# A change to a kernel

A Trainium2 kernel in Tile. Each change is traced through the code before it is run; then its result is given, and at the end why.

## The inputs

From the reference program:

~~~python
D_MODEL = 1024
BATCH = 1
SEQ = 2048
DEPTH = 1
CHUNK = 64
A_LEFT_CHUNKS = 8
A_BAND = (A_LEFT_CHUNKS + 1) * CHUNK
HEAD_DIM = 64
MIX_WIDTH = D_MODEL
A_HEADS = 8
A_WIDTH = A_HEADS * HEAD_DIM
B_HEADS = 4
B_WIDTH = B_HEADS * 2 * HEAD_DIM
A_MAX_REL = 128
A_REL_SIZE = 2 * A_MAX_REL + 1
T5_BUCKETS = 32
T5_MAX_DIST = 128
D_FF = 2816
CONV_WIDTH = 3
Q_BLOCK = 128
RMS_EPS = 1e-6
IN_COLS = 3 * A_WIDTH + 3 * B_WIDTH
kernel_name = "hybrid_chunked_diff_convffn_trunk"
_drawn_inputs = setup_inputs
def setup_inputs(seed: int = 0) -> dict:
    key = jax.random.key(seed)
    ks = jax.random.split(key, 20)
    f32 = jnp.float32
    nrm = lambda k, shape, scale: (jax.random.normal(k, shape, f32) * scale)
    return {
        "x": nrm(ks[0], (BATCH, SEQ, D_MODEL), 1.0),
        "attn_norm_g": 1.0 + nrm(ks[1], (DEPTH, D_MODEL), 0.02),
        "w_in": nrm(ks[2], (DEPTH, D_MODEL, IN_COLS), D_MODEL ** -0.5),
        "a_rel_bias": nrm(ks[3], (DEPTH, A_HEADS, A_REL_SIZE), 0.2),
        "t5_bias": nrm(ks[4], (T5_BUCKETS, 2 * B_HEADS), 0.2),
        "lambda_q1": nrm(ks[5], (DEPTH, HEAD_DIM), 0.1),
        "lambda_k1": nrm(ks[6], (DEPTH, HEAD_DIM), 0.1),
        "lambda_q2": nrm(ks[7], (DEPTH, HEAD_DIM), 0.1),
        "lambda_k2": nrm(ks[8], (DEPTH, HEAD_DIM), 0.1),
        "subln_g": 1.0 + nrm(ks[9], (DEPTH, 2 * HEAD_DIM), 0.02),
        "w_out": nrm(ks[10], (DEPTH, MIX_WIDTH, D_MODEL), MIX_WIDTH ** -0.5),
        "ffn_norm_g": 1.0 + nrm(ks[11], (DEPTH, D_MODEL), 0.02),
        "w_up": nrm(ks[12], (DEPTH, D_MODEL, 2 * D_FF), D_MODEL ** -0.5),
        "conv_w": nrm(ks[13], (DEPTH, CONV_WIDTH, 2 * D_FF), CONV_WIDTH ** -0.5),
        "conv_b": nrm(ks[14], (DEPTH, 2 * D_FF), 0.02),
        "w_down": nrm(ks[15], (DEPTH, D_FF, D_MODEL), D_FF ** -0.5),
        "final_norm_g": 1.0 + nrm(ks[16], (D_MODEL,), 0.02),
    }
def setup_inputs(seed=0):
    import zlib
    import numpy as np
    out = dict(_drawn_inputs(seed))
    spreads = {}
    factors = {'a_rel_bias': 6.279,
     'lambda_q1': 8.0,
     'lambda_k2': 2.745,
     'subln_g': 4.618,
     'ffn_norm_g': 4.076,
     'conv_b': 4.297,
     'final_norm_g': 2.86}
    for name, (base, spread) in spreads.items():
        noise = np.random.default_rng([zlib.crc32(name.encode()), seed]).standard_normal(out[name].shape)
        drawn = base * np.exp(spread * noise) if base else spread * noise
        out[name] = __import__('jax').numpy.asarray(drawn.astype(out[name].dtype))
    for name, factor in factors.items():
        out[name] = (out[name] * factor).astype(out[name].dtype)
    return out
~~~

## The kernel

This version passes the check below. Parts that the changes do not touch are left out, as marked.

~~~python
from contextlib import ExitStack
import concourse.bass as bass
import concourse.tile as tile
from concourse import bass_isa, mybir
from concourse.masks import make_identity
from concourse._compat import with_exitstack
F16 = mybir.dt.float16
F32 = mybir.dt.float32
I32 = mybir.dt.int32
BF16 = mybir.dt.bfloat16
AF = mybir.ActivationFunctionType
ALU = mybir.AluOpType
AX = mybir.AxisListType
PSUM = bass.MemoryType.PSUM
DRAM = bass.MemoryType.DRAM
P = 128
S = 2048
D = 1024
NC = D // P
NT = S // P
TG = 512
NG = S // TG
DFF = 2816
NB = DFF // P
EPS = 1e-6
NEG = -1.0e38
BIG = -3.0e38
# ... lines 28 to 33 stand in the diff
WF = False
PT = lambda tg, t: tg < 4
YB = 3
WQ = (2,)
LASTK = 3
MB = 3
T0 = 5
T1 = 10
AT = 0
XP = lambda tg, t: tg > 0
QS = 2.0 ** -19
LN14 = 9.704060527839234
AP = (0,)
BP = lambda i, g: g == 1 and i % 2 == 1
# ... lines 48 to 55 left out
NK = NB // 2
K1S = 9
TERMS = ((0, 0), (0, 1), (1, 0))
# ... lines 59 to 77 left out
):
    nc = tc.nc
    V, A = nc.vector, nc.scalar
    const = ctx.enter_context(tc.tile_pool(name="const", bufs=1))
    tiny = ctx.enter_context(tc.tile_pool(name="tiny", bufs=3))
# ... lines 83 to 94 left out
    def rsqrt(dst, ss, n, scale, eps, mul):
        w = tiny.tile([P, 4], F32, name="rs_v", bufs=4)[:, :n]
        y = tiny.tile([P, 4], F32, name="rs_y", bufs=4)[:, :n]
        a = tiny.tile([P, 4], F32, name="rs_a", bufs=4)[:, :n]
        k = 0.5 / (mul * mul)
        V.tensor_scalar(w, ss, scale * k, eps * k, ALU.mult, ALU.add)
        V.tensor_scalar(y.bitcast(I32), w.bitcast(I32), 1, None, ALU.logical_shift_right)
        V.tensor_scalar(y.bitcast(I32), y.bitcast(I32), -1.0, float(0x5F3759DF - 2 ** 22 - 2 ** 31), ALU.mult, ALU.add)
        for it in range(3):
            if n == 1:
                V.scalar_tensor_tensor(a, y, w, y, ALU.mult, ALU.mult)
            else:
                V.tensor_tensor(a, y, y, ALU.mult)
                V.tensor_tensor(a, a, w, ALU.mult)
            V.scalar_tensor_tensor(dst if it == 2 else y, a, 1.5, y, ALU.subtract, ALU.mult)
    def split(hi, lo, src, scale):
        A.activation(hi, src, AF.Copy, scale=scale)
        V.scalar_tensor_tensor(lo, src, scale, hi, ALU.mult, ALU.subtract)
# ... lines 113 to 117 left out
    def row_squares(raw, gmax, junk):
        ss = tiny.tile([P, 1], F32, name="ws_ss")
        A.activation(junk, raw, AF.Square, scale=gmax, accum_out=ss)
# ... lines 121 to 125 left out
    def scale_of(total, f, top, least):
        E = tiny.tile([P, 1], F32, name="ws_E", bufs=8)
        root_floor(E, total, least)
        RE = tiny.tile([P, 1], F32, name="ws_RE", bufs=8)
# ... lines 130 to 133 left out
    def norm_scale(r, src, junk):
        ss = tiny.tile([P, 1], F32, name="ss")
        A.activation(junk, src, AF.Square, accum_out=ss)
# ... lines 137 to 140 left out
    V.tensor_reduce(gam, ga, AX.X, ALU.max, apply_absolute_value=True)
# ... lines 142 to 153 left out
    nlam = const.tile([P, 1], F32, name="nlam")
    lnk = const.tile([P, 1], F32, name="lnk")
# ... lines 156 to 158 left out
    def wd_factor(kb, m):
        V.tensor_reduce(m[:, 0:1], m, AX.X, ALU.max)
        pow2_floor(pw[:, kb:kb + 1], m[:, 0:1], 2.0 ** -60)
        wds[kb] = tiny.tile([P, 1], F32, name="wd_sc", bufs=2)
        V.reciprocal(wds[kb], pw[:, kb:kb + 1])
        V.tensor_scalar(wds[kb], wds[kb], 2.0 ** 12, None, ALU.mult)
    hT = []
    repf = rep.rearrange("h a b -> h (a b)")
    with ExitStack() as at:
        kv = at.enter_context(tc.tile_pool(name="kv", bufs=8))
        sb = at.enter_context(tc.tile_pool(name="sb", bufs=2))
        wpool = at.enter_context(tc.tile_pool(name="wpool", bufs=1))
        gran = at.enter_context(tc.tile_pool(name="gran", bufs=8))
        ps_mm = at.enter_context(tc.tile_pool(name="ps_mm", bufs=MB, space=PSUM))
        ps_s = at.enter_context(tc.tile_pool(name="ps_s", bufs=7 - MB, space=PSUM))
        ps_o = at.enter_context(tc.tile_pool(name="ps_o", bufs=1, space=PSUM))
        o_bank, o_n = ps_o.tile([P, 4, P], F32, name="o"), [0]
        def bank_a():
            return ps_mm.tile([P, P], F32, name="am", tag="mm")
        def o_tile():
            o_n[0] += 1
            return o_bank[:, o_n[0] % 4]
        def granule(name, n=1024, dt=F32):
            shape = [P, n] if dt == F32 else [P, 2, n]
            return gran.tile(shape, dt, name=name, tag="S", bufs=8)
# ... lines 184 to 191 left out
        def fetch_x(i):
            xt = granule("xt")
            nc.sync.dma_start(xt, x[i * P:(i + 1) * P, :])
            return xt
        def make_h(tg, xts=None):
            h = hpool.tile([P, 2, NC, TG], F16, name="h")
            hT.append(h)
            for t in range(4):
                xt = xts[t] if xts else fetch_x(tg * 4 + t)
# ... lines 201 to 217 left out
        def make_lambda():
# ... lines 219 to 238 left out
            E = tiny.tile([P, 1], F32, name="lamE", tag="nsc", bufs=3)
            V.tensor_tensor(E, nlam, lam, ALU.max)
            V.tensor_scalar(E, E, float(S), 1.0, ALU.mult, ALU.add)
            V.tensor_scalar(E.bitcast(I32), E.bitcast(I32), 23, None, ALU.logical_shift_right)
            V.tensor_scalar(lnk, E.bitcast(I32), -127.0 - 14.0, -LN14 / 14.0, ALU.add, ALU.mult)
        def replicate(h0, rows):
            nc.gpsimd.dma_start(prof[h0:h0 + 8], rows)
            nc.gpsimd.dma_start(rep[h0:h0 + 8].rearrange("h p j -> p h j"),
                                prof[h0:h0 + 8].unsqueeze(0).to_broadcast([P, 8, PROF]))
        def make_profiles():
            rr = sb.tile([8, 257], F32, name="rr", tag="PT", bufs=3)
            nc.gpsimd.dma_start(rr, rel_rev)
            pa = sb.tile([8, PROF], F32, name="pa", tag="HL", bufs=2)
            V.tensor_copy(pa[:, 0:127], rr[:, 0:1].to_broadcast([8, 127]))
            V.tensor_copy(pa[:, 127:PROF], rr[:, 0:256])
            replicate(0, pa)
        def make_profiles_b():
            t5 = sb.tile([8, 32], F32, name="t5", tag="PT", bufs=3)
            nc.gpsimd.dma_start(t5, t5_t)
            pb = sb.tile([8, PROF], F32, name="pb", tag="HL", bufs=2)
            for j0, j1, k in T5_RUNS:
                V.tensor_copy(pb[:, j0:j1], t5[:, k:k + 1].to_broadcast([8, j1 - j0]))
            replicate(8, pb)
        def fetch_w(p, j):
            base = p * P if p < 4 else 1536 + (p - 4) * P
# ... lines 264 to 274 stand in the diff
                    V.tensor_scalar(raw[:, c], raw[:, c], gs[:, c:c + 1], None, ALU.mult)
                A.activation(hl[:, 0], raw, AF.Copy)
                V.tensor_tensor(hl[:, 1], raw, hl[:, 0], ALU.subtract)
            else:
                nc.gpsimd.tensor_tensor(raw, raw, gs.unsqueeze(2).to_broadcast([P, NC, P]), ALU.mult)
                A.activation(hl[:, 0], raw, AF.Copy)
                nc.gpsimd.tensor_tensor(hl[:, 1], raw, hl[:, 0], ALU.subtract)
            w["hl"][j], w["E"][j] = hl, (E, RE)
        def load_bias(w, p):
            (Eq, REq), (Ek, REk), (Ev, _) = (w["E"][j] for j in range(3))
            sc = tiny.tile([P, 1], F32, name="sc", bufs=3)
            V.tensor_scalar(sc, Eq, Ek, 2.0 ** -11, ALU.mult, ALU.mult)
            nsc = tiny.tile([P, 1], F32, name="nsc", bufs=3)
            V.tensor_scalar(nsc, sc, -1.0, None, ALU.mult)
            isc = tiny.tile([P, 1], F32, name="isc", bufs=3)
            V.tensor_scalar(isc, REq, REk, 2.0 ** 11, ALU.mult, ALU.mult)
            w["sc"], w["nsc"] = sc, nsc
            near = kv.tile([P, 2, 256], F32, name="near", bufs=2)
            h0 = 2 * p
            nc.sync.dma_start(
                near, repf[h0:h0 + 2, 127:127 + P * (PROF - 1)]
                .rearrange("h (p m) -> p h m", m=PROF - 1)[:, :, 0:256])
            A.activation(near, near, AF.Copy, scale=isc)
            if p < 4:
                V.tensor_scalar(fac[:, p:p + 1], Ev, 2.0 ** -4, None, ALU.mult)
                far = kv.tile([P, 2, 384], F32, name="far", bufs=1)
                V.tensor_copy(far, near[:, :, 0:1].to_broadcast([P, 2, 384]))
                V.memset(far[64:128, :, 0:64], NEG)
                w["far"] = far
            else:
                u = tiny.tile([P, 1], F32, name="u", bufs=3)
                V.tensor_scalar(u, Ev, 2.0 ** -4, None, ALU.mult)
# ... lines 307 to 348 stand in the diff
                nc.tensor.matmul(ps[hd], lhsT=qs[a:b, hd, 1, qc], rhs=ks[a:b, hd, kc], start=False, stop=True)
        ORDER = [4, 5, 0, 6, 1, 7, 2, 3]
        oTl = {}
        def store_oT(c, tg, osb):
            hl = sb.tile([P, 2, TG], F16, name="ohl", bufs=1)
            src = osb.rearrange("p a b -> p (a b)")
            A.activation(hl[:, 0], src, AF.Copy)
            V.tensor_tensor(hl[:, 1], src, hl[:, 0], ALU.subtract)
            last = c == ORDER[-1]
            st = kv.tile([P, 2, 4, P], F16, name="ost_l", tag="vs") if last else \
                sb.tile([P, 2, 4, P], F16, name="ost", bufs=1)
            nc.sync.dma_start_transpose(st.rearrange("p a t q -> p (a t) q"), hl.rearrange("p a b -> p (a b)"))
            if last:
                oTl[tg] = st
                return
            nc.sync.dma_start(oTd[tg, :, :, ORDER.index(c)], st)
# ... lines 365 to 482 stand in the diff
            for c in range(NC):
                raw = wpool.tile([P, D], F32, name="woraw", tag="wraw", bufs=2)
                nc.sync.dma_start(raw, w_out[c * P:(c + 1) * P, :])
                A.activation(raw, raw, AF.Square, accum_out=wam[:, c:c + 1])
        def scan_wd():
            m = tiny.tile([P, 4], F32, name="wd_m", bufs=2)[:, :2]
            for b in range(2):
                raw = wpool.tile([P, D], F32, name="wdfirst", tag="wraw", bufs=2)
                nc.sync.dma_start(raw, w_down[b * P:(b + 1) * P, :])
                V.tensor_reduce(m[:, b:b + 1], raw, AX.X, ALU.max, apply_absolute_value=True)
            wd_factor(0, m)
        def load_wo():
            ss = tiny.tile([P, 1], F32, name="ws_ss")
            V.tensor_tensor(wam, wam, fac, ALU.mult)
            V.tensor_tensor(wam, wam, fac, ALU.mult)
            V.tensor_reduce(ss, wam, AX.X, ALU.add)
            E, RE, gs = scale_of(all_rows(ss, bank_a), fac, 2.0 ** 13, 2.0 ** -120)
            iv = const.tile([P, 1], F32, name="oinv")
            V.tensor_scalar(iv, E, 2.0 ** -13, None, ALU.mult)
            oinv.append(iv)
            for c in range(NC):
                if c % 4 == 0:
                    hl = hpool.tile([P, 2, 4, D], F16, name="wohl", tag="h")
                raw = wpool.tile([P, D], F32, name="woraw", tag="wraw", bufs=2)
                nc.sync.dma_start(raw, w_out[c * P:(c + 1) * P, :])
                split(hl[:, 0, c % 4], hl[:, 1, c % 4], raw, gs[:, c:c + 1])
                wo.append(hl[:, :, c % 4])
        def out_proj(pc):
            for t in range(4):
                ss = tiny.tile([P, 2], F32, name="ss2")
                xs = []
                for sd in range(2):
                    i = (2 * pc + sd) * 4 + t
                    oT = wpool.tile([P, 2, NC - 1, P], F16, name="oT", tag="whl", bufs=4)
                    nc.sync.dma_start(oT.rearrange("p a c q -> p (a c) q"),
                                      oTd[2 * pc + sd, :, :, :, t].rearrange("p a c q -> p (a c) q"))
                    lhs = [oT[:, :, c] for c in range(NC - 1)] + [oTl[2 * pc + sd][:, :, t]]
                    xt = kv.tile([P, D], F32, name="x1k", tag="qs", bufs=2) if pc and sd else \
                        wpool.tile([P, D], F32, name="x1", tag="wraw", bufs=2)
                    nc.sync.dma_start(xt, x[i * P:(i + 1) * P, :])
                    ps = [ps_mm.tile([P, TG], F32, name="omm", tag="mm") for n in range(2)]
                    for n in range(2):
                        k = 0
                        for c, oc in enumerate(lhs):
                            for a, b in TERMS:
# ... lines 528 to 535 stand in the diff
                    xs.append((xt, xn))
                r = tiny.tile([P, 2], F32, name="r2")
                rsqrt(r, ss, 2, 1.0 / D, EPS, 256.0)
                for sd, (xt, xn) in enumerate(xs):
                    A.activation(xn, xt, AF.Copy, scale=r[:, sd:sd + 1])
                H = slice(0, TG), slice(TG, D)
                L, R = (xn for _, xn in xs)
                T12, T34 = granule("T12"), granule("T34")
                V.tensor_tensor(T12[:, H[0]], R[:, H[0]], L[:, H[0]], ALU.subtract)
                V.tensor_tensor(T12[:, H[1]], R[:, H[1]], T12[:, H[0]], ALU.subtract)
                nc.gpsimd.tensor_tensor(T34[:, H[0]], R[:, H[1]], R[:, H[0]], ALU.subtract)
                V.tensor_tensor(T34[:, H[1]], L[:, H[1]], T12[:, H[1]], ALU.subtract)
                for op, n, src, eng in ((0, 2, L, nc.gpsimd), (2, 1, R[:, H[1]], V), (3, 2, T12, V), (5, 2, T34, V)):
                    hl = gran.tile([P, n, 2, TG], F16, name="hl", tag="S", bufs=8)
                    s3 = src.rearrange("p (n d) -> p n d", n=n)
                    A.activation(hl[:, :, 0], s3, AF.Copy)
                    eng.tensor_tensor(hl[:, :, 1], s3, hl[:, :, 0], ALU.subtract)
# ... lines 553 to 626 stand in the diff
        a2 = tiny.tile([P, 1], F32, name="ds_a2", bufs=1)
        e2 = ea.rearrange("p (k two) -> p k two", two=2)
        V.tensor_tensor(t, e2[:, :k1, 0], e2[:, :k1, 1], ALU.max)
        V.tensor_tensor(t, t, pw[:, :k1], ALU.mult)
        V.tensor_tensor(t, t, t, ALU.mult)
        V.tensor_reduce(a1, t, AX.X, ALU.add)
        root_floor(a2, all_rows(a1, bank_f), 2.0 ** -120)
        iv = const.tile([P, 1], F32, name=f"dinv{k1}")
        V.tensor_scalar(iv, a2, 2.0 ** -23, None, ALU.mult)
        V.reciprocal(a1, a2)
        sc = const.tile([P, k1], F32, name=f"gsc{k1}")
        V.tensor_scalar(sc, pw[:, :k1], a1, 2.0 ** 11, ALU.mult, ALU.mult)
        return sc, iv
    tpool = [ctx.enter_context(tc.tile_pool(name=f"tpool{i}", bufs=1, reuse_waits="tile")) for i in range(3)]
    ps_f = ctx.enter_context(tc.tile_pool(name="ps_f", bufs=8, space=PSUM, reuse_waits="tile"))
    def bank_f():
        return ps_f.tile([P, TG], F32, name="am", tag="mm")
    with ExitStack() as fx:
# ... lines 645 to 647 left out
        def product(ps, hl, pc, wop, top, start=True):
# ... lines 649 to 657 left out
        side = [nc.scalar]
# ... lines 659 to 665 left out
        def wd_scan(kb, c, raw):
            if c == 0:
                wdm[kb] = tiny.tile([P, 4], F32, name="wd_m", bufs=2)
# ... lines 669 to 697 left out
        class Weights:
# ... lines 699 to 736 left out
            def part(self, k, low):
# ... lines 738 to 745 left out
            def first(self):
                self.fetch()
                self.scan()
                ss = tiny.tile([P, 1], F32, name="ws_a2")
# ... lines 750 to 759 left out
        class Piece:
# ... lines 761 to 773 left out
            def product(self, s):
                hl, pc = self.u.hl, self.pc
                if s in (0, 1, 2, 3, 5):
                    ps = ps_f.tile([P, TG], F32, name="mm")
                    setattr(self, ("m1", "m6", "m7", "m5", None, "m4")[s], ps)
                ps = (self.m1, self.m6, self.m7, self.m5, self.m1, self.m4, self.m5)[s] if s > 5 else \
# ... lines 780 to 800 left out
            def conv(self, j, tap):
                if tap == 2:
# ... lines 803 to 808 left out
                    A.activation(Y, self.U[j][:, 2:], AF.Identity, bias=cb[:, cj:cj + 1],
                                 scale=self.u.taps[j][:, 2:3])
# ... lines 811 to 847 left out
        with tc.manual_schedule(engines={ET.PE, ET.DVE, ET.Activation, ET.Pool, ET.SP}):
# ... lines 849 to 943 left out
    with ExitStack() as dx:
# ... lines 945 to 952 left out
        for kb in range(NK):
# ... lines 954 to 962 left out
        def load_g(q, kb, scale):
# ... lines 964 to 966 left out
            S = tail().rearrange("p (a n) -> p a n", a=4)
# ... lines 968 to 976 left out
            ps = [ps_f.tile([P, TG], F32, name="mm") for _ in range(7)]
# ... lines 978 to 1014 left out
            xt = xs_.tile([P, 2, D], F32, name="xt", tag="x")
# ... lines 1016 to 1025 left out
                ss = tiny.tile([P, 2], F32, name="ss")
# ... lines 1027 to 1039 left out
def kernel(**inputs):
# ... lines 1041 to 1066 left out
    for name, v in lay.items():
        v = _np.ascontiguousarray(v)
        arrays[f"in_{name}_dram"] = v
        args.append(nc.dram_tensor(f"in_{name}_dram", v.shape, _mybir.dt.from_np(v.dtype), kind="ExternalInput").ap())
    args.append(nc.dram_tensor("out_dram", (S, D), F32, kind="ExternalOutput").ap())
# ... lines 1072 to 1075 left out
~~~

## The check

Each version is built for the chip and then run in the instruction-level simulator with its race detector on. The run must end, and the outputs must be finite and agree with the reference within bounds. A version can fail by a data race, a semaphore race, a deadlock, NaN or inf, wrong values, a read of memory that it has not written, or a refusal by the build. The simulator fills memory that was never written with NaN and refuses most reads of bytes that still belong to an earlier tile. Tile gives a tile its slot at its first write; tiles of one tag take their slots in the order in which the code first writes them, while other ready work may be reordered; a deadlock over slots is found when the kernel is built.

## Change 1, to the kernel above

~~~diff
--- before.py
+++ after.py
@@ -28,6 +28,8 @@
 PROF = 383
 HP = 1000
 HA = 1000
+NH2 = 8
+LAG = 2
 KF = True
 Q1 = True
 FIRST = "xwxxxw"
@@ -264,11 +266,14 @@
             raw = wpool.tile([P, NC, P], F32, name="wraw", bufs=2)
             nc.sync.dma_start(raw, w_in[:, base + 512 * j: base + 512 * j + P].rearrange("(c p) n -> p c n", p=P))
             return raw
-        def load_w(w, p, j, first=False, raw=None):
+        def scan_w(w, p, j, raw=None):
             raw = raw or fetch_w(p, j)
             hl = wpool.tile([P, 2, NC, P], F16, name="whl", bufs=4)
             ss = row_squares(raw, gam, hl.rearrange("p a c n -> p (a c n)").bitcast(F32)
                              .rearrange("p (c n) -> p c n", c=NC))
+            w["raw"][j] = raw, hl, ss
+        def load_w(w, j, first=False):
+            raw, hl, ss = w["raw"].pop(j)
             E, RE, gs = scale_of(all_rows(ss, bank_a), ga, 2.0 ** 13, 2.0 ** -80)
             if first:
                 for c in range(NC):
@@ -307,42 +312,59 @@
                 w["u"] = u
             V.memset(near[0:64, :, 192:256], NEG)
             w["near"] = near
-        def project(w, tg, j):
-            hl, h = w["hl"][j], hT[tg]
-            ps = ps_mm.tile([P, TG], F32, name="mm")
+        def project(ps, hl, h, t0, t1, step):
             n = 0
             for c in range(NC):
                 for a, b in TERMS:
-                    nc.tensor.matmul(ps, lhsT=hl[:, a, c, :], rhs=h[:, b, c, :], start=n == 0, stop=n == 3 * NC - 1)
+                    nc.tensor.matmul(ps, lhsT=hl[:, a, c, :], rhs=h[:, b, c, t0:t1], start=n == 0, stop=n == 3 * NC - 1)
                     n += 1
-            return ps
+                    if n % step == 0 and n < 3 * NC:
+                        yield
         def proj_k(w, tg):
-            ks = kv.tile([P, 2, TG], F16, name="ks")
-            ps = project(w, tg, 1)
+            ps = ps_mm.tile([P, TG], F32, name="mm")
+            yield from project(ps, w["hl"][1], hT[tg], 0, TG, 6)
+            ks = w["k"][tg] = kv.tile([P, 2, TG], F16, name="ks")
             with tc.high_priority(offset=HP):
                 split(ks[0:64, 0], ks[64:128, 0], ps[0:64], QS)
                 split(ks[64:128, 1], ks[0:64, 1], ps[64:128], QS)
-            return ks
+            yield
         def proj_v(w, tg):
-            vs = kv.tile([P, 2, 4, P], F16, name="vs")
+            ps = ps_mm.tile([P, TG], F32, name="mm")
+            yield from project(ps, w["hl"][2], hT[tg], 0, TG, 6)
+            vs = w["v"][tg] = kv.tile([P, 2, 4, P], F16, name="vs")
             vt = granule("vt", TG, F16)
-            ps = project(w, tg, 2)
             with tc.high_priority(offset=HP):
                 split(vt[:, 0], vt[:, 1], ps, QS)
             nc.sync.dma_start_transpose(vs.rearrange("p a t q -> p (a t) q"), vt.rearrange("p a b -> p (a b)"))
-            return vs
-        def proj_q(w, tg):
-            qs = kv.tile([P, 2, 2, TG], F16, name="qs", bufs=2)
-            ps = project(w, tg, 0)
+            yield
+        def proj_v_first(w, tg):
+            vs = w["v"][tg] = kv.tile([P, 2, 4, P], F16, name="vs")
+            hl, h = w["hl"][2], hT[tg]
+            ps = ps_mm.tile([P, 4, P], F32, name="mm")
+            for t in range(4):
+                n = 0
+                for c in range(NC):
+                    for a, b in TERMS:
+                        nc.tensor.matmul(ps[:, t], lhsT=h[:, a, c, t * P:(t + 1) * P], rhs=hl[:, b, c, :],
+                                         start=n == 0, stop=n == 3 * NC - 1)
+                        n += 1
+            with tc.high_priority(offset=HP):
+                split(vs[:, 0], vs[:, 1], ps, QS)
+        def proj_q(w, k):
+            i0 = w["halves"][k] * 2
+            ps = ps_mm.tile([P, 2 * P], F32, name="mq", tag="mm")
+            yield from project(ps, w["hl"][0], hT[i0 // 4], i0 % 4 * P, (i0 % 4 + 2) * P, 12)
+            qs = w["q"][w["halves"][k]] = kv.tile([P, 2, 2, 2 * P], F16, name="qs", bufs=4)
             with tc.high_priority(offset=HP):
                 for hd, (a, b) in enumerate(((0, 64), (64, 128))):
                     split(qs[a:b, hd, 0], qs[a:b, hd, 1], ps[a:b], QS)
             nc.scalar.dma_start(qs[64:128, 0, 0], qs[0:64, 0, 0])
             nc.scalar.dma_start(qs[0:64, 1, 0], qs[64:128, 1, 0])
-            return qs
-        def scores(ps, qs, t, groups, k0, k1):
+            yield
+        def scores(ps, w, i, k0, k1):
             g = k0 // TG
-            ks, kc, qc = groups[g][0], slice(k0 - g * TG, k1 - g * TG), slice(t * P, (t + 1) * P)
+            ks, kc, qc = w["k"][g], slice(k0 - g * TG, k1 - g * TG), slice(i % 2 * P, (i % 2 + 1) * P)
+            qs = w["q"][i // 2]
             for hd in range(2):
                 nc.tensor.matmul(ps[hd], lhsT=qs[:, hd, 0, qc], rhs=ks[:, hd, kc], start=True, stop=False)
             for hd, (a, b) in enumerate(((0, 64), (64, 128))):
@@ -365,118 +387,137 @@
         def pieces(k0, k1, cuts):
             at_ = sorted({k0, k1} | {c for c in cuts if k0 < c < k1} | set(range(-(-k0 // TG) * TG, k1, TG)))
             return [(a, b) for a, b in zip(at_[:-1], at_[1:]) if b > a]
-        def attn_a(p, w, qs, groups, tg):
-            osb = sb.tile([P, 4, P], F32, name="osb", bufs=2)
-            for t in range(4):
-                i = tg * 4 + t
-                W = min(i * P, 512) + P
-                k0 = (i + 1) * P - W
-                N = min(W, 256)
-                F = W - N
-                mx = tiny.tile([P, 2, 2], F32, name="mx")
-                l = tiny.tile([P, 2], F32, name="l")
-                nb = tiny.tile([P, 2], F32, name="nb")
-                hl = sb.tile([P, 2, 2, W], F16, name="phl", tag="HL", bufs=2)
-                pt = sb.tile([P, 2, 2, W // P, P], F16, name="pt", tag="PT", bufs=3)
-                Sm, m = [granule("St", W) for hd in range(2)], [BIG, BIG]
-                for part, (a, b) in enumerate(((F, W), (0, F))):
-                    if a == b:
-                        continue
-                    ps = [ps_s.tile([P, 512], F32, name="s") for hd in range(2)]
-                    for ka, kb in pieces(k0 + a, k0 + b, ()):
-                        scores([p_[:, ka - k0 - a:kb - k0 - a] for p_ in ps], qs, t, groups, ka, kb)
-                    for hd in range(2):
-                        bias = w["far"][:, hd, 384 - F:] if part else w["near"][:, hd, 256 - N:]
-                        V.tensor_tensor_reduce(Sm[hd][:, a:b], ps[hd][:, :b - a], bias, 1.0, m[hd],
-                                               ALU.add, ALU.max, mx[:, hd, part:part + 1])
-                        m[hd] = mx[:, hd, part:part + 1]
-                V.tensor_scalar(nb, mx[:, :, 1 if F else 0], w["nsc"], LN14, ALU.mult, ALU.add)
+        def front_a(w, i):
+            W = min(i * P, 512) + P
+            k0 = (i + 1) * P - W
+            N = min(W, 256)
+            F = W - N
+            mx = tiny.tile([P, 2, 2], F32, name="mx")
+            l = tiny.tile([P, 2], F32, name="l")
+            nb = tiny.tile([P, 2], F32, name="nb")
+            hl = sb.tile([P, 2, 2, W], F16, name="phl", tag="HL", bufs=2)
+            pt = sb.tile([P, 2, 2, W // P, P], F16, name="pt", tag="PT", bufs=3)
+            Sm, m = [granule("St", W) for hd in range(2)], [BIG, BIG]
+            for part, (a, b) in enumerate(((F, W), (0, F))):
+                if a == b:
+                    continue
+                ps = [ps_s.tile([P, 512], F32, name="s") for hd in range(2)]
+                for ka, kb in pieces(k0 + a, k0 + b, ()):
+                    scores([p_[:, ka - k0 - a:kb - k0 - a] for p_ in ps], w, i, ka, kb)
                 for hd in range(2):
-                    St = Sm[hd]
-                    A.activation(St, St, AF.Exp, bias=nb[:, hd:hd + 1], scale=w["sc"], accum_out=l[:, hd:hd + 1])
-                    A.activation(hl[:, 0, hd], St, AF.Copy)
-                    (nc.gpsimd if hd in AP else V).tensor_tensor(hl[:, 1, hd], St, hl[:, 0, hd], ALU.subtract)
-                nc.sync.dma_start_transpose(pt.rearrange("p a h b q -> p (a h b) q"),
-                                            hl.rearrange("p a h w -> p (a h w)"))
-                rl = tiny.tile([P, 2], F32, name="rl")
-                V.reciprocal(rl, l)
-                o = o_tile().rearrange("p (h d) -> p h d", h=2)
-                nb_ = W // P
+                    bias = w["far"][:, hd, 384 - F:] if part else w["near"][:, hd, 256 - N:]
+                    V.tensor_tensor_reduce(Sm[hd][:, a:b], ps[hd][:, :b - a], bias, 1.0, m[hd],
+                                           ALU.add, ALU.max, mx[:, hd, part:part + 1])
+                    m[hd] = mx[:, hd, part:part + 1]
+                yield
+            V.tensor_scalar(nb, mx[:, :, 1 if F else 0], w["nsc"], LN14, ALU.mult, ALU.add)
+            for hd in range(2):
+                St = Sm[hd]
+                A.activation(St, St, AF.Exp, bias=nb[:, hd:hd + 1], scale=w["sc"], accum_out=l[:, hd:hd + 1])
+                A.activation(hl[:, 0, hd], St, AF.Copy)
+                (nc.gpsimd if hd in AP else V).tensor_tensor(hl[:, 1, hd], St, hl[:, 0, hd], ALU.subtract)
+            nc.sync.dma_start_transpose(pt.rearrange("p a h b q -> p (a h b) q"),
+                                        hl.rearrange("p a h w -> p (a h w)"))
+            rl = tiny.tile([P, 2], F32, name="rl", bufs=6)
+            V.reciprocal(rl, l)
+            w["P"][i] = pt, rl, k0
+        def back_a(w, i):
+            pt, rl, k0 = w["P"].pop(i)
+            tg, t = i // 4, i % 4
+            if tg not in w["o"]:
+                w["o"][tg] = sb.tile([P, 4, P], F32, name="osb", bufs=2), 0
+            osb, done = w["o"][tg]
+            o = o_tile().rearrange("p (h d) -> p h d", h=2)
+            nb_ = pt.shape[3]
+            for hd in range(2):
+                for b in range(nb_):
+                    kt = k0 // P + b
+                    vs = w["v"][kt // 4]
+                    for k_, (a, c_) in enumerate(TERMS):
+                        nc.tensor.matmul(o[:, hd], lhsT=pt[:, a, hd, b], rhs=vs[:, c_, kt % 4, hd * 64:hd * 64 + 64],
+                                         start=b == 0 and k_ == 0, stop=b == nb_ - 1 and k_ == 2)
+                if hd == 0:
+                    yield
+            V.tensor_tensor(osb[:, t].rearrange("p (h d) -> p h d", h=2), o,
+                            rl.unsqueeze(2).to_broadcast([P, 2, 64]), ALU.mult)
+            w["o"][tg] = osb, done + 1
+            if done == 3:
+                store_oT(w["p"], tg, osb)
+            yield
+        def front_b(w, i):
+            W = (i + 1) * P
+            F = W - min(W, 256)
+            l = tiny.tile([P, 2, 2], F32, name="lb")
+            nb = tiny.tile([P, 2], F32, name="nb")
+            gr = [(g0, min(W, g0 + 1024)) for g0 in range(0, W, 1024)]
+            Sm = [[granule("St", b - a) for a, b in gr] for hd in range(2)]
+            mx, m = tiny.tile([P, 2, 8], F32, name="mxb"), [BIG, BIG]
+            for f, (a, b) in enumerate(reversed(pieces(0, W, (F,)))):
+                ps = [ps_s.tile([P, 512], F32, name="s") for hd in range(2)]
+                scores([p_[:, :b - a] for p_ in ps], w, i, a, b)
                 for hd in range(2):
-                    for b in range(nb_):
-                        kt = k0 // P + b
-                        vs = groups[kt // 4][1]
-                        for k_, (a, c_) in enumerate(TERMS):
-                            nc.tensor.matmul(o[:, hd], lhsT=pt[:, a, hd, b], rhs=vs[:, c_, kt % 4, hd * 64:hd * 64 + 64],
-                                             start=b == 0 and k_ == 0, stop=b == nb_ - 1 and k_ == 2)
-                V.tensor_tensor(osb[:, t].rearrange("p (h d) -> p h d", h=2), o,
-                                rl.unsqueeze(2).to_broadcast([P, 2, 64]), ALU.mult)
-                if t == 3:
-                    store_oT(p, tg, osb)
+                    if a >= F:
+                        bias = w["near"][:, hd, 256 - (W - a):256 - (W - b)]
+                    else:
+                        bias = w["near"][:, hd, 0:1].to_broadcast([P, b - a])
+                    g, a0 = a // 1024, a % 1024
+                    V.tensor_tensor_reduce(Sm[hd][g][:, a0:a0 + b - a], ps[hd][:, :b - a], bias, 1.0, m[hd],
+                                           ALU.add, ALU.max, mx[:, hd, f:f + 1])
+                    m[hd] = mx[:, hd, f:f + 1]
                 yield
-        def attn_b(p, w, qs, groups, tg):
-            osb = sb.tile([P, 4, P], F32, name="osb", bufs=2)
-            ssq = tiny.tile([P, 4], F32, name="ssq")
-            for t in range(4):
-                i = tg * 4 + t
-                W = (i + 1) * P
-                F = W - min(W, 256)
-                l = tiny.tile([P, 2, 2], F32, name="lb")
-                nb = tiny.tile([P, 2], F32, name="nb")
-                gr = [(g0, min(W, g0 + 1024)) for g0 in range(0, W, 1024)]
-                Sm = [[granule("St", b - a) for a, b in gr] for hd in range(2)]
-                mx, m = tiny.tile([P, 2, 8], F32, name="mxb"), [BIG, BIG]
-                for f, (a, b) in enumerate(reversed(pieces(0, W, (F,)))):
-                    ps = [ps_s.tile([P, 512], F32, name="s") for hd in range(2)]
-                    scores([p_[:, :b - a] for p_ in ps], qs, t, groups, a, b)
-                    for hd in range(2):
-                        if a >= F:
-                            bias = w["near"][:, hd, 256 - (W - a):256 - (W - b)]
-                        else:
-                            bias = w["near"][:, hd, 0:1].to_broadcast([P, b - a])
-                        g, a0 = a // 1024, a % 1024
-                        V.tensor_tensor_reduce(Sm[hd][g][:, a0:a0 + b - a], ps[hd][:, :b - a], bias, 1.0, m[hd],
-                                               ALU.add, ALU.max, mx[:, hd, f:f + 1])
-                        m[hd] = mx[:, hd, f:f + 1]
-                V.tensor_scalar(nb, mx[:, :, f], w["nsc"], lnk, ALU.mult, ALU.add)
-                for hd in range(2):
-                    for g in range(len(gr)):
-                        A.activation(Sm[hd][g], Sm[hd][g], AF.Exp, bias=nb[:, hd:hd + 1], scale=w["sc"],
-                                     accum_out=l[:, hd, g:g + 1])
-                if len(gr) == 2:
-                    V.tensor_tensor(l[:, :, 0], l[:, :, 0], l[:, :, 1], ALU.add)
-                rl = tiny.tile([P, 2], F32, name="rl")
-                V.reciprocal(rl, l[:, :, 0])
-                ratio = tiny.tile([P, 1], F32, name="ratio")
-                V.tensor_scalar(ratio, rl[:, 1:2], l[:, 0, 0:1], nlam, ALU.mult, ALU.mult)
-                o = o_tile()
-                for g, (a, b) in enumerate(gr):
-                    n = b - a
-                    if BP(i, g):
-                        A.activation(Sm[1][g], Sm[1][g], AF.Copy, scale=ratio)
-                        nc.gpsimd.tensor_tensor(Sm[0][g], Sm[0][g], Sm[1][g], ALU.add)
-                    else:
-                        V.scalar_tensor_tensor(Sm[0][g], Sm[1][g], ratio, Sm[0][g], ALU.mult, ALU.add)
-                    hl = sb.tile([P, 2, n], F16, name="phl", tag="HL", bufs=2)
-                    A.activation(hl[:, 0], Sm[0][g], AF.Copy)
-                    nc.gpsimd.tensor_tensor(hl[:, 1], Sm[0][g], hl[:, 0], ALU.subtract)
-                    pt = sb.tile([P, 2, n // P, P], F16, name="pt", tag="PT", bufs=3)
-                    nc.sync.dma_start_transpose(pt.rearrange("p a b q -> p (a b) q"),
-                                                hl.rearrange("p a w -> p (a w)"))
-                    for j in range(n // P):
-                        kt = a // P + j
-                        vs = groups[kt // 4][1]
-                        for k_, (a_, c_) in enumerate(TERMS):
-                            nc.tensor.matmul(o, lhsT=pt[:, a_, j], rhs=vs[:, c_, kt % 4, :],
-                                             start=kt == 0 and k_ == 0, stop=kt == i and k_ == 2)
-                V.tensor_scalar(osb[:, t], o, rl[:, 0:1], w["u"], ALU.mult, ALU.mult)
-                A.activation(o, osb[:, t], AF.Square, accum_out=ssq[:, t:t + 1])
-                if t == 3:
-                    r = tiny.tile([P, 4], F32, name="rb")
-                    rsqrt(r, ssq, 4, 1.0 / P, EPS, 2.0 ** 11)
-                    V.tensor_tensor(osb, osb, r.unsqueeze(2).to_broadcast([P, 4, P]), ALU.mult)
-                    store_oT(p, tg, osb)
-                yield
+            V.tensor_scalar(nb, mx[:, :, f], w["nsc"], lnk, ALU.mult, ALU.add)
+            for hd in range(2):
+                for g in range(len(gr)):
+                    A.activation(Sm[hd][g], Sm[hd][g], AF.Exp, bias=nb[:, hd:hd + 1], scale=w["sc"],
+                                 accum_out=l[:, hd, g:g + 1])
+            if len(gr) == 2:
+                V.tensor_tensor(l[:, :, 0], l[:, :, 0], l[:, :, 1], ALU.add)
+            rl = tiny.tile([P, 2], F32, name="rl", bufs=6)
+            V.reciprocal(rl, l[:, :, 0])
+            ratio = tiny.tile([P, 1], F32, name="ratio")
+            V.tensor_scalar(ratio, rl[:, 1:2], l[:, 0, 0:1], nlam, ALU.mult, ALU.mult)
+            pts = []
+            for g, (a, b) in enumerate(gr):
+                n = b - a
+                if BP(i, g):
+                    A.activation(Sm[1][g], Sm[1][g], AF.Copy, scale=ratio)
+                    nc.gpsimd.tensor_tensor(Sm[0][g], Sm[0][g], Sm[1][g], ALU.add)
+                else:
+                    V.scalar_tensor_tensor(Sm[0][g], Sm[1][g], ratio, Sm[0][g], ALU.mult, ALU.add)
+                hl = sb.tile([P, 2, n], F16, name="phl", tag="HL", bufs=2)
+                A.activation(hl[:, 0], Sm[0][g], AF.Copy)
+                nc.gpsimd.tensor_tensor(hl[:, 1], Sm[0][g], hl[:, 0], ALU.subtract)
+                pt = sb.tile([P, 2, n // P, P], F16, name="pt", tag="PT", bufs=3)
+                nc.sync.dma_start_transpose(pt.rearrange("p a b q -> p (a b) q"),
+                                            hl.rearrange("p a w -> p (a w)"))
+                pts.append((pt, a // P, n // P))
+            w["P"][i] = pts, rl
+        def back_b(w, i):
+            pts, rl = w["P"].pop(i)
+            tg, t = i // 4, i % 4
+            if tg not in w["o"]:
+                w["o"][tg] = sb.tile([P, 4, P], F32, name="osb", bufs=2), 0
+                w["ssq"][tg] = tiny.tile([P, 4], F32, name="ssq")
+            (osb, done), ssq = w["o"][tg], w["ssq"][tg]
+            o = o_tile()
+            for pt, kt0, n in pts:
+                for j in range(n):
+                    kt = kt0 + j
+                    vs = w["v"][kt // 4]
+                    for k_, (a_, c_) in enumerate(TERMS):
+                        nc.tensor.matmul(o, lhsT=pt[:, a_, j], rhs=vs[:, c_, kt % 4, :],
+                                         start=kt == 0 and k_ == 0, stop=kt == i and k_ == 2)
+                    if j % 4 == 3 and kt < i:
+                        yield
+            V.tensor_scalar(osb[:, t], o, rl[:, 0:1], w["u"], ALU.mult, ALU.mult)
+            A.activation(o, osb[:, t], AF.Square, accum_out=ssq[:, t:t + 1])
+            w["o"][tg] = osb, done + 1
+            if done == 3:
+                r = tiny.tile([P, 4], F32, name="rb")
+                rsqrt(r, ssq, 4, 1.0 / P, EPS, 2.0 ** 11)
+                V.tensor_tensor(osb, osb, r.unsqueeze(2).to_broadcast([P, 4, P]), ALU.mult)
+                store_oT(w["p"], tg, osb)
+            yield
         wam = const.tile([P, NC], F32, name="wam")
         wo, oinv = [], []
         def scan_wo():
@@ -528,8 +569,11 @@
                                 nc.tensor.matmul(ps[n], lhsT=oc[:, a], rhs=wo[ORDER[c]][:, b, n * TG:(n + 1) * TG],
                                                  start=k == 0, stop=k == 3 * NC - 1)
                                 k += 1
+                                if k % 6 == 0 and k < 3 * NC:
+                                    yield
                         xn = xt[:, n * TG:(n + 1) * TG]
                         V.scalar_tensor_tensor(xn, ps[n], oinv[0], xn, ALU.mult, ALU.add)
+                        yield
                     nc.gpsimd.dma_start(x1d[i], xt)
                     xn = granule("xn")
                     A.activation(xn, xt, AF.Square, accum_out=ss[:, sd:sd + 1])
@@ -553,74 +597,128 @@
                     nc.sync.dma_start(
                         td[pc, op:op + n, t * P:(t + 1) * P].rearrange("n t a d -> t n (a d)"),
                         hl.rearrange("p n a d -> p n (a d)"))
-                yield
-        def weights():
-            return {"hl": {}, "E": {}}
-        w = weights()
-        groups, qn = {}, None
+        def weights(n):
+            p = ORDER[n]
+            order = list(range(NT)) if p < 4 else [i for a in range(NT // 2) for i in (a, NT - 1 - a)]
+            halves = []
+            for i in order:
+                if i // 2 not in halves:
+                    halves.append(i // 2)
+            return dict(p=p, order=order, halves=halves, hl={}, E={}, raw={}, k={}, v={}, q={}, P={}, o={}, ssq={})
+        def run(unit):
+            for _ in unit:
+                pass
+        w = weights(0)
         xts, raws = [], []
         for k in FIRST:
             if k == "x":
                 xts.append(fetch_x(len(xts)))
             else:
                 raws.append(fetch_w(ORDER[0], 2 - len(raws)))
-        if WF:
-            load_w(w, ORDER[0], 2, True, raws[0])
         for tg in range(NG):
             make_h(tg, xts if tg == 0 else None)
             if tg == 0:
-                if not WF:
-                    load_w(w, ORDER[0], 2, True, raws[0])
-                load_w(w, ORDER[0], 1, KF, raws[1])
-                load_w(w, ORDER[0], 0, Q1)
-            vs = proj_v(w, tg)
-            groups[tg] = proj_k(w, tg), vs
+                for k, j in enumerate((2, 1, 0)):
+                    scan_w(w, ORDER[0], j, raws[k] if k < len(raws) else None)
+                    load_w(w, j, (True, KF, Q1)[k])
+            proj_v_first(w, tg)
+            run(proj_k(w, tg))
             if tg == 0:
-                qn = proj_q(w, 0)
+                run(proj_q(w, 0))
                 make_lambda()
                 make_profiles_b()
                 load_bias(w, ORDER[0])
-        def attend(it, n):
-            with tc.high_priority(offset=HA):
-                for _ in range(n):
-                    next(it)
-        LAST = (2, 0, 2), (1, 0, 3, 0, 0)
-        for n, p in enumerate(ORDER):
-            nw, ng = None, {}
-            if n == AT:
-                make_profiles()
-            if n < 7:
-                nw = weights()
-                for j in (1, 2, 0):
-                    load_w(nw, ORDER[n + 1], j)
-                load_bias(nw, ORDER[n + 1])
-                if n == 6:
-                    scan_wo()
-                    scan_wd()
-            else:
-                load_wo()
-            first = out_proj(0)
-            for tg in range(NG):
-                qs = qn
-                if tg + 1 < NG:
-                    qn = proj_q(w, tg + 1)
-                elif nw is not None:
-                    qn = proj_q(nw, 0)
-                tiles = (attn_a if p < 4 else attn_b)(p, w, qs, groups, tg)
-                if nw is not None:
-                    attend(tiles, 4)
-                    ng[tg] = proj_k(nw, tg), proj_v(nw, tg)
-                elif tg < 2:
-                    attend(tiles, 4)
-                else:
-                    for k in LAST[tg - 2]:
-                        if k:
-                            attend(tiles, k)
-                        else:
-                            next(first)
-            w, groups = nw, ng
-        for _ in out_proj(1):
-            pass
+        run(proj_q(w, 1))
+        make_profiles()
+        ws = [w] + [weights(n) for n in range(1, NH2)]
+        first = out_proj(0)
+        def units(n):
+            w = ws[n]
+            q = [proj_q(w, k) for k in range(2, 8)]
+            if n == NH2 - 1:
+                kv_ = [[proj_k(w, g), proj_v(w, g)] for g in (2, 3)]
+                return q[:2] + kv_[0] + q[2:4] + kv_[1] + q[4:]
+            x = ws[n + 1]
+            k, v = [proj_k(x, g) for g in range(NG)], [proj_v(x, g) for g in range(NG)]
+            qx = [proj_q(x, 0), proj_q(x, 1)]
+            if n == NH2 - 2:
+                return q[:2] + [k[0]] + q[2:4] + [k[1], v[0]] + q[4:] + [v[1]] + qx
+            return q[:2] + k[:2] + q[2:4] + k[2:] + q[4:] + v[:2] + qx + v[2:]
+        def beside(n):
+            todo = {}
+            if n == 0:
+                todo[0, 0] = lambda: scan_w(ws[1], ORDER[1], 1)
+                todo[0, 1] = lambda: load_w(ws[1], 1)
+            if n + 1 < NH2:
+                x = ws[n + 1]
+                todo[3, 0] = lambda: scan_w(x, ORDER[n + 1], 2)
+                todo[4, 1] = lambda: load_w(x, 2)
+                todo[7, 0] = lambda: scan_w(x, ORDER[n + 1], 0)
+                todo[8, 1] = lambda: (load_w(x, 0), load_bias(x, ORDER[n + 1]))
+            if n + 2 < NH2:
+                todo[13, 0] = lambda: scan_w(ws[n + 2], ORDER[n + 2], 1)
+                todo[14, 1] = lambda: load_w(ws[n + 2], 1)
+            if n == NH2 - 2:
+                todo[10, 0] = scan_wo
+                todo[13, 0] = scan_wd
+            if n == NH2 - 1:
+                todo[8, 1] = load_wo
+            return todo
+        CHUNKS = {NH2 - 2: 32, NH2 - 1: 28}
+        UNTIL = {NH2 - 1: 11}
+        def attention():
+            behind = []
+            def pull(todo, k):
+                for _ in range(k):
+                    while todo:
+                        try:
+                            next(todo[0])
+                            break
+                        except StopIteration:
+                            todo.pop(0)
+            for n, w in enumerate(ws):
+                fill, side, got = units(n), beside(n), 0
+                steps = UNTIL.get(n, NT)
+                for s_, i in enumerate(w["order"]):
+                    a = w["p"] < 4
+                    with tc.high_priority(offset=HA):
+                        fr = (front_a if a else front_b)(w, i)
+                        slots = sum(1 for _ in pieces(0, (i + 1) * P, ((i + 1) * P - min((i + 1) * P, 256),))) if not a \
+                            else (1 if i < 2 else 2)
+                    back = []
+                    if len(behind) >= LAG:
+                        bw, bi = behind.pop(0)
+                        back = [(back_a if bw["p"] < 4 else back_b)(bw, bi)]
+                    want = CHUNKS.get(n, 48) * (s_ + 1) // steps - got if s_ < steps else 0
+                    got += want
+                    for k in range(slots):
+                        with tc.high_priority(offset=HA):
+                            next(fr)
+                        if (s_, 0) in side and k == 0:
+                            side[s_, 0]()
+                        with tc.high_priority(offset=HA):
+                            pull(back, 2)
+                        pull(fill, want * (k + 1) // slots - want * k // slots)
+                        if (s_, 1) in side and k == 0:
+                            side[s_, 1]()
+                    with tc.high_priority(offset=HA):
+                        run(fr)
+                        for g in back:
+                            run(g)
+                    behind.append((w, i))
+                    if n == NH2 - 1 and s_ >= steps:
+                        pull([first], 4)
+                for u in fill:
+                    run(u)
+            while behind:
+                bw, bi = behind.pop(0)
+                with tc.high_priority(offset=HA):
+                    run((back_a if bw["p"] < 4 else back_b)(bw, bi))
+                pull([first], 8)
+            run(first)
+            run(out_proj(1))
+        with tc.manual_schedule(engines={mybir.EngineType.PE}):
+            attention()
     def down_scale(k1):
         t = tiny.tile([P, NK], F32, name="ds_t", bufs=1)[:, :k1]
         a1 = tiny.tile([P, 1], F32, name="ds_a1", bufs=1)
~~~

### Trace

1. Hunks in order.
 - Constants `NH2 = 8`, `LAG = 2`.
 - `load_w` splits into `scan_w` and `load_w` (tags `wraw`, `whl`, dict `w["raw"]`).
 - Projections become generators. `proj_v_first` is new, with four accumulations in one `mm` bank. `qs` becomes `[P, 2, 2, 2 * P]` with `bufs=4` in pool `kv`.
 - `attn_a` and `attn_b` split into `front_*` and `back_*`. They touch tags `S`, `HL`, `PT` (3), `osb` (2), `rl` (now 6), `ssq` and the `o` bank.
 - `out_proj` gets finer yields.
 - The driver becomes `units`, `beside` and `attention`, under `manual_schedule` for PE.

2. Generator counts. `project` with step 6 yields at n = 6, 12, 18, and `proj_k` adds a last yield, so K and V take 4 chunks each. Q with step 12 takes 2.
 - Generic unit: 6 q (12) + 4 k (16) + 4 v (16) + 2 qx (4) = 48.
 - Unit 6: 12 + 8 + 8 + 4 = 32.
 - Unit 7: 12 + 16 = 28.
 These equal the defaults in `CHUNKS.get(n, 48)` and `{NH2 - 2: 32, NH2 - 1: 28}`. `front_a` yields once for i < 2 and otherwise twice, as `slots` says. `front_b` yields once per piece, and `slots` uses the same `pieces` call. No `StopIteration` escapes `next(fr)`.

3. Are the weights present when a projection starts? In unit 0, step 0 pulls 3 chunks, all q. `load_w(ws[1], 1)` runs at (0, 1), before `k[0]` starts at chunk 5. V starts at chunk 29, step 9, and its weights load at (4, 1). qx starts at chunk 37, step 12, and its weights load at (8, 1). In unit 6, `v[0]` starts at chunk 17, step 8, and qx at chunk 29, step 14. All are in time.

4. Slots of `qs`, four. A B unit has halves 0, 7, 1, 6, 2, 5, 3, 4. k = 2 and 3 are made in steps 0 and 1 and used from steps 4 and 5. k = 4 is made at step 4 and takes the slot of half 0, last read at step 2. k = 5 at step 5 takes half 7, last read at step 3. k = 6 at step 8 takes k = 2, last read at step 6. k = 7 at step 9 takes k = 3, last read at step 7. qx0 and qx1 at step 12 take k = 4 and 5, last read at steps 10 and 11. In unit 7, k = 6 starts at step 9 and is used at step 12. With four slots PE order has no cycle.

5. Slots of `PT`, three, with lag 2. In a B unit i = 0, 15, 1, 14 … alternates one tile (W ≤ 1024) and two (i ≥ 8). While tile s is written, s-1 is held and `back` of s-2 drains: 1 + 2 or 2 + 1 = 3. At a seam, i = 8 (two) is followed by one tile, again 3. `run(fr)` writes `pt` before the rest of `back` in code, yet those back matmuls do not need the new `pt`, so PE proceeds. Closed.

6. Does PE order close a cycle through `S`, `HL` or `ps_s`? Scores of s need `ps_s` evacuated into at most 4 granules. Granules of s-1 need HL, then PT, then the back of s-3, which is earlier on PE. No cycle.

7. `osb`, two slots. B opens tg 0 and 3, which finish at i = 3 and 12, then tg 1 and 2. Two suffice. `done == 3` means the fourth tile, since the count is incremented only in the dict. Closed.

8. `ks` and `vs`, eight each. Unit n+1 writes the ninth `ks` after all fronts of unit n in PE order. The last `vs` of unit n is read by step 1 of the next unit, and new V is made from step 9. `ost_l` of unit 7 finds the `vs` slots of unit 6 free.

9. `whl`, four. The fullest point is unit 6 after (7, 0): old j0 and new j1, j2, j0, which is four. At step 13 of unit 5, 42 chunks are done, so old j0 and new j1 are free. In unit 7 the fill ends at step 11, before `oT` takes these slots. `wohl` needs two `h` slots at step 8; hT[0] and hT[1] were last read in `q[:2]`. Closed.

10. PSUM groups. The Trainium skill's PSUM page says `first_mm` clears bits over the bank in the quadrants written. `proj_v_first` finishes group t before t+1 starts. `back_b` yields with its `o` group open, but the matmuls between go to `ps_s` or `ps_mm`, and only one back is open. Values survive. The banks are 3 + 4 + 1 = 8.

11. Is tag `qs` consistent? `out_proj` still has `kv.tile([P, D], F32, name="x1k", tag="qs", bufs=2)`. Before, `qs` was 2·2·512·2 = 4096 B with two buffers, and `x1k` is 1024·4 = 4096 B with two. Now `qs` is 2048 B with `bufs=4`, while `x1k` stays 4096 B with `bufs=2`. Slots of one tag take the largest size, so four slots cost 16384 B, not 8192 B. The two calls also state different counts for one tag.

12. Bytes per partition of the pools live in the attention phase, before the change:
 - kv: ks 16384, vs 16384, qs 8192, near 4096, far 3072 = 48128.
 - sb: HL 2 × 5120 = 10240, PT 3 × 5120 = 15360, ohl 2048, ost 2048, osb 4096 = 33792.
 - wpool: wraw 8192, whl 16384 = 24576.
 - gran: 8 × 4096 = 32768.
 - h: four groups are live at once, since `hT[0..3]` feed every unit: 4 × 16384 = 65536.
 The sum is 204800. The Trainium skill's SBUF page gives about 208 KiB usable, 212992 B. Before, about 8000 B remained for `const` and `tiny`.

13. After the change, `qs` adds 8192, giving 212992 exactly. `const` holds `nlam`, `lnk`, `wam` and more, and `tiny` has dozens of small slots, with `rl` grown by three. Each is padded to at least 32 B, so the total passes the limit. No buffer in the diff shrinks to pay for this, because `qs` at half width is held at 4096 B by `x1k`. The left-out lines of `kernel` could change the scratch reserve; the printed lines do not show that.

14. Weighing. Schedule, slot cycles, accumulation and indices all close. The fault found is the shared tag `qs`: 4 × 4096 B where 4 × 2048 B would fit, with unequal `bufs`. Either a refused mismatch or missing SBUF space stops the build before any simulation. Should the pool tolerate two counts and a larger space exist, the version would likely pass. The forecast is a refusal by the build.

Verdict before the run: the build refuses it (chance of passing: 36 in 100).

### Result

The version was refused by the build.

~~~text
AssertionError: In a pool, same tags must have the same bufs, align_bytes and offset, but bufs 2 != 4 or align_bytes 32 != 32 or offset None != None for qs
  line 721, in kernel_body: attention()
  line 719, in attention: run(out_proj(1))
  line 609, in run: for _ in unit:
  line 561, in out_proj: xt = kv.tile([P, D], F32, name="x1k", tag="qs", bufs=2) if pc and sd else \
~~~

## Trying a fix

Step 11 found this fault. In the message, `bufs 2` is `x1k` in `out_proj(1)` and `4` is `qs` in `proj_q`; alignment and offset agree. `x1k` needs a 4096 B slot outside tag `qs`; tag `S` has that size and count 8 already, so no bytes are added.

~~~diff
--- before.py
+++ after.py
@@ -559,5 +559,5 @@
                                       oTd[2 * pc + sd, :, :, :, t].rearrange("p a c q -> p (a c) q"))
                     lhs = [oT[:, :, c] for c in range(NC - 1)] + [oTl[2 * pc + sd][:, :, t]]
-                    xt = kv.tile([P, D], F32, name="x1k", tag="qs", bufs=2) if pc and sd else \
+                    xt = granule("x1k") if pc and sd else \
                         wpool.tile([P, D], F32, name="x1", tag="wraw", bufs=2)
                     nc.sync.dma_start(xt, x[i * P:(i + 1) * P, :])
~~~

Tag `qs` then holds only 2048 B tiles in four slots, 8192 B as before the change, so only `rl` grows. In `out_proj(1)` each `t` writes nine tiles of tag `S` into eight slots; `x1k` is free once `xn` is copied and stored, before the last `hl` needs a slot. The new PE order was never scheduled or simulated, so a hidden deadlock or race remains the main risk. Chance of passing: 70 in 100.

The patched version passed the check.

The run confirms that the tag conflict was the fault: the patched version builds and passes the simulator, though it was not run on a chip. The patch cures it and keeps four `qs` slots. `x1k` leaves the slots that it shared with `qs` and now waits in turn in tag `S`. "free once `xn` is copied and stored" is wrong: `xt` is copied into `xn` and stored. Two `TG`-wide halves under `qs`, with the same `bufs=4`, might have been another mend; that was not tried.

## Why change 1 failed

Within a pool, all `tile()` calls that share a tag, whether given by `tag=` or taken from the tile's name as for `qs` in `proj_q`, must have the same buffer count, alignment and offset. Before the change both calls on this tag stated the same count. The conflict shows late because the second call stands under `if pc and sd`: `out_proj(0)` never reaches it, and all attention units are written first.

On a chip. The build refuses this version, so no program exists and nothing reaches a chip.

The trace in hindsight. The forecast was right. Step 11 decided it, with "The two calls also state different counts for one tag"; step 14 left it level with missing space, and in the message only the count differs.
Step 9: "the fill ends at step 11" is wrong. `UNTIL` is 11 and 28·11//11 = 28 at `s_` = 10, so it ends in step 10. Its "42 chunks are done" holds after step 13; the `(13, 0)` scan runs at 39, with `w["hl"][0]` and `x`'s `j` = 1 already free. It also says that hT[0] and hT[1] were last read in `q[:2]`; in unit 7 `q[:2]` covers halves 2 and 3 and reads only hT[1], while hT[0] was last read by `qx` in unit 6, which is earlier still.
Step 4 puts `qx1` at step 12. Its chunks are 39 and 40, and step 12 ends at 39, so its `qs` tile is written in step 13, still after step 11.
Step 8 has new V made from step 9. That holds for the generic unit; V starts in step 8 of unit 6 and in step 3 of unit 7, still after step 1. None of these slips changes the verdict.
Steps 12 and 13 rest on left-out `hpool`, `const` and `tiny` sizes; their overflow was a guess that neither run settles, since the refusal came first and the patched version lacks the 8192 B growth.

To carry over. When a change alters the `bufs`, alignment, offset or tag of a tile, look up every other `tile()` call in that pool with the same tag, named or by default, including calls in functions the diff leaves mostly alone, and compare count, alignment and offset. Sizes may differ, but the largest sets every slot of the tag, so count the bytes as well.
